# A change to a kernel

A Trainium2 kernel in raw Bass. Each change is traced through the code before it is run; then its result is given, and at the end why.

## The inputs

From the reference program:

~~~python
D_MODEL = 1024
BATCH = 1
SEQ = 256
DEPTH = 2
DEC_BATCH = 8
DEC_SEQ = 8
PAST_LEN = 2048
PAGE_SIZE = 128
D_PLE = 256
N_BRANCH = 4
BRANCH_W = D_MODEL // N_BRANCH
CONV_W = 4
CHUNK = 64
EPS = 1e-6
GDN_H = 4
GDN_DK = 64
GDN_DV = BRANCH_W // GDN_H
GDN_QK = GDN_H * GDN_DK
GDN_CONV_CH = 2 * GDN_QK + BRANCH_W
HG_H = 4
HG_DK = 64
HG_DV = BRANCH_W // HG_H
HG_QK = HG_H * HG_DK
SSD_H = 4
SSD_P = BRANCH_W // SSD_H
SSD_G = 2
SSD_N = 128
SSD_CONV_CH = BRANCH_W + 2 * SSD_G * SSD_N
ML_H = 4
ML_DK = 32
ML_DV = BRANCH_W // ML_H
ML_QK = ML_H * ML_DK
D_FF = ((8 * D_MODEL // 3 + 255) // 256) * 256
N_EXPERTS = 8
TOP_K = 2
N_DENSE = (DEPTH + 1) // 2
N_MOE = DEPTH // 2
IN_SPLITS = (GDN_CONV_CH, GDN_H, GDN_H, BRANCH_W,
             HG_QK, HG_QK, BRANCH_W, BRANCH_W,
             BRANCH_W, SSD_CONV_CH, SSD_H,
             ML_QK, ML_QK, BRANCH_W, ML_H, ML_H, BRANCH_W,
             N_BRANCH * D_MODEL)
N_IN = sum(IN_SPLITS)
F32 = jnp.float32
~~~

The reference program's inputs, by name, type and shape:

~~~text
x_prompt: float32 [1, 256, 1024]
x_sample: float32 [8, 8, 1024]
state_gdn_conv: float32 [2, 8, 3, 768]
state_gdn: float32 [2, 8, 4, 64, 64]
state_hgrn: float32 [2, 8, 4, 64, 64]
state_ssd_conv: float32 [2, 8, 3, 768]
state_ssd: float32 [2, 8, 4, 64, 128]
state_mlstm_c: float32 [2, 8, 4, 32, 64]
state_mlstm_n: float32 [2, 8, 4, 32]
state_mlstm_m: float32 [2, 8, 4]
p_prompt: float32 [2, 1, 256, 256]
p_sample: float32 [2, 8, 8, 256]
g_mix: float32 [2, 1024]
w_in: float32 [2, 1024, 7956]
gdn_conv_w: float32 [2, 4, 768]
gdn_a_log: float32 [2, 4]
gdn_dt_bias: float32 [2, 4]
gdn_norm: float32 [2, 64]
hgrn_lb: float32 [2, 256]
hgrn_norm: float32 [2, 64]
ssd_conv_w: float32 [2, 4, 768]
ssd_conv_b: float32 [2, 768]
ssd_a_log: float32 [2, 4]
ssd_dt_bias: float32 [2, 4]
ssd_d: float32 [2, 4]
ssd_norm: float32 [2, 256]
ml_ig_b: float32 [2, 4]
ml_fg_b: float32 [2, 4]
ml_norm: float32 [2, 64]
w_branch: float32 [2, 4, 256, 1024]
w_out: float32 [2, 1024, 1024]
g_ffn: float32 [2, 1024]
w_ff_gate: float32 [1, 1024, 2816]
w_ff_up: float32 [1, 1024, 2816]
w_ff_down: float32 [1, 2816, 1024]
w_router: float32 [1, 1024, 8]
w_ex_gate: float32 [1, 8, 1024, 2816]
w_ex_up: float32 [1, 8, 1024, 2816]
w_ex_down: float32 [1, 8, 2816, 1024]
w_ple: float32 [2, 256, 1024]
w_ple_gate: float32 [2, 1024, 1024]
g_ple: float32 [2, 1024]
g_final: float32 [1024]
~~~

## The kernel

This version passes the check below. Parts that the changes do not touch are left out, as marked.

~~~python
from contextlib import ExitStack
import numpy as np
import concourse.bass as bass
from concourse import mybir
F32 = mybir.dt.float32
U32 = mybir.dt.uint32
ALU = mybir.AluOpType
ACT = mybir.ActivationFunctionType
AX = mybir.AxisListType
DM, SEQ, NB, DS, DEPTH = 1024, 256, 8, 8, 2
T = SEQ + NB * DS
KT = DM // 128
FF = ((8 * DM // 3 + 255) // 256) * 256
FT = FF // 128
# ... lines 15 to 19 left out
R = 5
SLAB = 8 * 256
XPW = 3 + SEQ + NB * (3 + DS)
PROJ = ["gdn_in0", "gdn_in1", "gdn_in2", "ml_qk", "hg_q", "ssd_in0", "ssd_in1", "ssd_in2", "hg_v", "ml_v",
        "gdn_z", "hg_g", "ssd_z", "hg_f", "ml_o"]
# ... lines 25 to 32 stand in the diff
CAP = 3 * TW
WID = (256, 256, 192)
RND = 9
N_X = 8 * len(WID) + FT // 2
# ... lines 37 to 42 left out
def released(i):
    s, j = divmod(i, 8)
# ... lines 45 to 50 left out
def slot_plan():
    order = sorted(range(NE * N_X), key=lambda n: (n // N_X, released(n % N_X), n % N_X))
    done = {n: k for k, n in enumerate(order)}
# ... lines 54 to 76 left out
        self.sem, self.names, self.count = sem, names.split(), 0
    def at(self, rnd, name):
        return self.sem, rnd * len(self.names) + self.names.index(name) + 1
# ... lines 80 to 83 left out
def trunk_kernel(nc, xT, pT, cst_d, par_d, slabs, xslabs, wsm_d, wr_d, st_conv, st_gdn, st_hg, st_ssd, st_mlc, st_mln, st_mlm,
# ... lines 85 to 87 left out
    with ctx:
        def sb(name, shape, dt=F32):
            return ctx.enter_context(nc.sbuf_tensor(name, shape, dt))
        def sem(name):
            return ctx.enter_context(nc.semaphore(name))
        PJ, Q0, Q1, Q2 = [ctx.enter_context(nc.psum_tensor(n, [128, 2, 512], F32)) for n in ("PJ", "Q0", "Q1", "Q2")]
# ... lines 94 to 98 left out
        BR = sb("BR", [128, 4, 2, T])
        wsm = sb("wsm", [128, KT, 32])
        wr = sb("wr", [128, KT, NE])
        NT = 640
        N_MIX = 11 * NT + 6 * XPW + 12 * T + 4 * NT + 13 * NT
        mix = sb("mix", [128, N_MIX])
# ... lines 105 to 132 left out
        at = [0]
# ... lines 134 to 143 left out
        XROW = pairs(part(NT))
# ... lines 145 to 187 left out
        slab_in = [sem(f"slab_in{i}") for i in range(R)]
        slab_done = sem("slab_done")
# ... lines 190 to 196 left out
        norm_dve = Steps(sem("norm_dve"), "rstd " + " ".join(f"u{i}" for i in range(KT // 2)))
# ... lines 198 to 215 left out
        sd_pe = Steps(sem("sd_pe"), "xtok btok cb " + " ".join(f"k{c}" for c in range(NPB)) + " t1 t2 t3 "
                      + " ".join(f"y{c}" for c in range(NPB)) + " t_0 t_1 y_0 k_0 y_1 k_1 nss")
        sd_act = Steps(sem("sd_act"), "dexp egrow xt btp bts t1 t2 t3 t_0 t_1 osq root")
# ... lines 219 to 222 left out
        ml_dve = Steps(sem("ml_dve"), "m0 " + " ".join(f"sc{c} mm{c}" for c in range(NPB))
                       + " inj scs mms xtk sub min selm sel we0 wpre mt qw wt0 wt kw "
                       + " ".join(f"s{c}" for c in range(NPB)) + " ux dmx drc oo sd sn0 ss on rn2 br")
        gat_pe, prod_pe, gat_act, gat_dve = sem("gat_pe"), sem("prod_pe"), sem("gat_act"), sem("gat_dve")
# ... lines 227 to 232 stand in the diff
        utok_pad = sem("utok_pad")
        dn_dve = sem("dn_dve")
        rt_pe = Steps(sem("rt_pe"), "utok logit rank")
        rt_dve = Steps(sem("rt_dve"), "lg max idx idf d s r w2 oh0 oh1 M ohw comb rk0 rk1 RK cnt flag")
        rt_act = Steps(sem("rt_act"), "utok0 utok1 utok2 e")
        def xpart(n, _a=[0]):
            a = mix[:, _a[0]:_a[0] + n]
            _a[0] += n
            assert _a[0] <= 11 * NT + 6 * XPW + 6 * T
            return a
        hidT = xpart(FT * CAP).rearrange("p (f t) -> p f t", f=FT)
# ... lines 244 to 256 left out
        X_NAMES = ("selw", "sel", "selt_pe", "selt", "xg_pe", "xg", "silu", "hid", "hidt_pe", "hidt", "yg", "scat", "hadd",
                   "slab_done")
        main = {n: sem("x_" + n) for n in X_NAMES}
        over = {n: sem("o_" + n) for n in X_NAMES}
# ... lines 261 to 267 stand in the diff
        def sg(m):
            return sgs[:, m % 8, :] if m % 8 < 4 else (gz, hgv)[m % 8 // 2 - 2][:, m % 2, :]
        assert (KT + 4) * T <= 6 * XPW + 6 * T
        pt = pairs(scr[:, 11 * NT:12 * NT])
        ple0 = 11 * NT + 6 * XPW + 6 * T
# ... lines 273 to 278 stand in the diff
        TOTAL = sum(PER_LAYER)
        ple_slab = [BASE[1] - 4, TOTAL - 4]
        first_x = BASE[1] + N_PROJ + N_GATED + N_OUT + 1
        def xslot(j):
            return ring[:, (first_x + j) % R, :] if j < R else xring[:, j - R, :]
        def xwide(i):
            return 8 * WID[i // 8] if i < 8 * len(WID) else SLAB
        def x_free(n):
            e, i = divmod(X_ORDER[n - RX], N_X)
# ... lines 288 to 291 left out
        def h_tile(k, i):
# ... lines 293 to 296 left out
            return ((gat_dve, 32 * (k // 3) - 8 + i + 1), (out_ev, 8 * (k // 3) + i + 1), (dn_dve, i + 1))[k % 3]
        def prod_bank(i):
            return 1 - i % 2 if i // 8 == 3 else 1
        def slab(n):
            return ring[:, n % R, :].rearrange("p (k c) -> p k c", k=8)
        def slab2(n):
            return ring[:, n % R, :].rearrange("p (k c) -> p k c", k=2)
        block = ctx.enter_context(nc.Block())
        @block.sync
        def _(sp):
            def load(n, src):
                if n >= R:
                    sp.wait_ge(slab_done, n - R + 1)
                sp.dma_start(ring[:, n % R, :], src).then_inc(slab_in[n % R], 16)
            def xsrc(e, i):
                return xslabs[bass.ds(e * N_X + i, 1), :, 0:xwide(i)].rearrange("a p c -> (a p) c")
            def load_expert(e):
                for i in range(N_X):
                    n = e * N_X + i
                    if n < R:
                        sp.wait_ge(slab_done, first_x + n - R + 1)
                    elif n < RX:
                        sp.wait_ge(*norm_pe.at(3 * (DEPTH - 1) + 1, "ss"))
                        sp.wait_ge(ple_ev, 8 * DEPTH)
                    else:
                        sp.wait_ge(main["slab_done"], x_free(n))
                    sp.dma_start(xslot(X_SLOT[n])[:, 0:xwide(i)], xsrc(e, i)).then_inc(main["slab_in"][X_SLOT[n]], 16)
            def load_over(e, c0):
                for i in range(N_X):
                    sp.wait_ge(over["slab_done"], e * N_X + (c0 * N_X + released(i - RO) if i >= RO
                                                             else (c0 - 1) * N_X + released(i - RO + N_X)))
                    sp.dma_start(xslot(i % RO)[:, 0:xwide(i)], xsrc(e, i)).then_inc(over["slab_in"][i % RO], 16)
# ... lines 329 to 340 left out
            with sp.If(sp.value_load(flag[0:1, 0:1], min_val=0, max_val=1)):
                sp.wait_ge(main["slab_done"], (NE + 1) * N_X)
# ... lines 343 to 345 left out
                sp.wait_ge(over["slab_done"], ((GROUPS - 1) * NE + 1) * N_X)
            for n in range(first_x, TOTAL):
                last = max(m for m in range(NE * N_X) if X_SLOT[m] == n - first_x)
                sp.wait_ge(main["slab_done"], N_X + last // N_X * N_X + released(last % N_X))
                load(n, slabs[n])
            for k in range(KT // 2):
                sp.wait_ge(*norm_dve.at(N_NORM - 1, f"u{k}"))
# ... lines 353 to 355 left out
        def _(pool):
            for l in range(DEPTH):
# ... lines 358 to 360 left out
                else:
                    pool.wait_ge(*norm_dve.at(0, "rstd"))
# ... lines 363 to 401 left out
        def _(pe):
            mmul = nc.tensor.matmul
            def take(n):
                pe.wait_ge(slab_in[n % R], 16 * (n // R + 1))
# ... lines 406 to 412 left out
            def u_ready(norm, k):
                if norm is not None and k % 2 == 0:
                    pe.wait_ge(*norm_dve.at(norm, f"u{k // 2}"))
            def linear(n, j, out, rhs, k0=0, k1=KT, start=True, stop=True, norm=None):
                w = slab(n)
                for k in range(k0, k1):
                    u_ready(norm, k)
                    last = mmul(out, w[:, k - k0, j * 128:(j + 1) * 128], rhs[:, k, :],
                                start=(start and k == k0), stop=(stop and k == k1 - 1))
                return last
# ... lines 423 to 435 left out
            for l in range(DEPTH):
# ... lines 437 to 441 left out
                def proj(k):
                    for i in range(tile[0], tile[0] + k):
# ... lines 444 to 448 left out
                        linear(n0 + i // 2, i % 2, PJ[:, i % 2, 0:T], u, norm=None if i else 3 * l)\
                            .then_inc(slab_done if i % 2 else proj_pe, 1)
# ... lines 451 to 453 left out
                def logits(k):
                    for i in range(ltile[0], ltile[0] + k):
                        n, t = i // 8, i % 8
                        m = 40 * l + i
                        if i == 0:
                            pe.wait_ge(proj_ev, 2 * N_PROJ * (l + 1))
# ... lines 460 to 463 left out
                        linear(first_slab[n] + t // 2, t % 2, PJ[:, 0, 0:T], u).then_inc(gat_pe, 1)
                    ltile[0] += k
                def ple_logit(n4, t):
# ... lines 467 to 470 left out
                    linear(n4 + t // 2, t % 2, PJ[:, t % 2, 0:T], u, norm=None if t else 3 * l + 2)\
                        .then_inc(slab_done if t % 2 else gat_pe, 1)
                def ple_products(n):
                    pe.wait_ge(ple_in, 16 * (l + 1))
                    take(n)
                    for t in range(KT):
                        if t >= 2:
                            pe.wait_ge(ple_ev, 8 * l + t - 1)
# ... lines 479 to 481 left out
                        last.then_inc(slab_done if t == KT - 1 else ple_pe, 1)
                def products(k):
                    for i in range(ptile[0], ptile[0] + k):
# ... lines 485 to 498 left out
                        last.then_inc(slab_done if t % 2 else prod_pe, 2 if t == 7 else 1)
# ... lines 500 to 803 left out
                for q in range(2):
                    for i in range(2):
                        mmul(Q2[LN[i], q, SEQ:T], ONES[LN[i], 0:64], WT[LN[i], q, SEQ:T], start=True, stop=False)
                    for b in range(NB):
                        cols = slice(SEQ + DS * b, SEQ + DS * (b + 1))
                        for i in range(2):
                            last = mmul(Q2[LN[i], q, cols], stn[LN[i], q, b:b + 1].to_broadcast([64, 64]), QW[LN[i], q, cols],
# ... lines 811 to 832 left out
                n2 = n0 + N_PROJ + N_GATED
                pe.wait_ge(gat_dve, 32 * l + 24)
                for s in range(N_OUT):
                    take(n2 + s)
                    for j in range(2):
# ... lines 838 to 840 left out
                        linear(n2 + s, j, PJ[:, j, 0:T], merged).then_inc(slab_done if j else out_pe, 1)
                        if s or j:
                            norm_tile(3 * l + 1, 2 * s + j - 1)
                norm_tile(3 * l + 1, KT - 1)
# ... lines 845 to 872 stand in the diff
                    norm_tile(3 * l + 2, KT - 2)
                    norm_tile(3 * l + 2, KT - 1)
                def gather(x, e, c0, bank):
                    pe.wait_ge(x["sel"], e + (c0 + 1))
                    for k in range(KT):
                        for t, (t0, t1) in enumerate(TT):
# ... lines 879 to 881 left out
                def ready(x, e, c0, i):
                    if x is main:
                        n = e * N_X + i
                        pe.wait_ge(x["slab_in"][X_SLOT[n]], 16 * X_TURN[n])
                        return xslot(X_SLOT[n])
                    per = N_X // RO
                    pe.wait_ge(x["slab_in"][i % RO], e * (16 * per) + 16 * ((c0 - 1) * per + i // RO + 1))
                    return xslot(i % RO)
                def half_round(x, e, c0, r, up, bank):
                    s, a = divmod(r, 3)
                    w = WID[s]
                    wb = ready(x, e, c0, 8 * s + up)[:, 0:8 * w].rearrange("p (k c) -> p k c", k=KT)
                    wa = ready(x, e, c0, 8 * s + 2 + 2 * a + up)[:, 0:8 * w].rearrange("p (k c) -> p k c", k=KT)
                    out = (Q0, Q1)[bank][:, up, 0:w]
# ... lines 896 to 899 left out
                    last.then_inc(x["slab_done"], 2 if a == 2 else 1)
                def hid_turn(x, e, c0, r, bank):
                    s, a = divmod(r, 3)
                    pe.wait_ge(x["hid"], e * RND + (c0 * RND + r + 1))
                    pe.wait_ge(x["hidt"], e * RND + (c0 * RND + r - 1))
                    nc.tensor.transpose(PJ[:, bank, 0:128], hidr[:, bank, 0:128], ID)
                    w = 128 if s < 2 else 64
                    nc.tensor.transpose(PJ[0:w, bank, 128:256], hidr[:, bank, 128:128 + w], ID).then_inc(x["hidt_pe"], 1)
                def down(x, e, c0, bank):
# ... lines 909 to 911 left out
                    for d in range(FT // 2):
                        w = ready(x, e, c0, 8 * len(WID) + d).rearrange("p (r c) -> p r c", r=2)
                        for r in range(2):
# ... lines 915 to 917 left out
                            for q in range(3):
                                cols = slice(256 * q, 256 * q + 256)
                                first, end = f == 0, f == FT - 1
# ... lines 921 to 923 left out
                        last.then_inc(x["slab_done"], 1)
# ... lines 925 to 936 left out
                def start(x):
# ... lines 938 to 941 left out
                    pe.sem_inc(x["slab_done"], N_X)
                def experts():
                    gather(main, 0, 1, 0)
                    for e in range(NE):
                        for r in range(RND):
# ... lines 947 to 951 left out
                            pe.wait_ge(main["hid"], e * RND + RND + r - 1)
# ... lines 953 to 960 left out
                        if e < NE - 1:
                            pe.wait_ge(main["hid"], e * RND + RND + RND - 1)
# ... lines 963 to 968 left out
                def expert_over(e, c0):
# ... lines 970 to 972 left out
                    for r in range(RND):
                        pe.wait_ge(over["hid"], e * RND + (c0 * RND + r - 1))
# ... lines 975 to 986 left out
                else:
                    for t, (t0, t1) in enumerate(TT):
                        if t == 1:
                            pe.wait_ge(ple_ev, 8 * (l + 1))
# ... lines 991 to 1029 left out
        def _(act):
# ... lines 1031 to 1045 left out
            def norm(k):
# ... lines 1047 to 1059 left out
            def conv_act(l, g, c):
                m = (2 * l + g) * 6 + c
                act.wait_ge(conv_tap, 8 * (m + 1))
                av(C6[g][:, c, :], cacc[g][:, m % 2, :], ACT.Silu).then_inc(conv_silu, 1)
# ... lines 1064 to 1074 left out
            for l in range(DEPTH):
# ... lines 1076 to 1085 left out
                def proj(k):
                    for i in range(tile[0], tile[0] + k):
# ... lines 1088 to 1091 left out
                        else:
                            act.wait_ge(slab_done, BASE[l] + i // 2 + 1)
# ... lines 1094 to 1115 left out
                def logits(k):
                    for i in range(ltile[0], ltile[0] + k):
# ... lines 1118 to 1120 left out
                        else:
                            act.wait_ge(slab_done, ple_slab[l] + (i - 32) // 2 + 1)
# ... lines 1123 to 1126 left out
                        av(sg(m), PJ[:, i % 2 if i >= 32 else 0, 0:T], ACT.Sigmoid).then_inc(gat_act, 1)
# ... lines 1128 to 1155 left out
                for m, Q in ((0, Q0), (1, Q2), (2, Q0)):
# ... lines 1157 to 1159 left out
                    av(GR[m], Q[:, :, 0:T], ACT.Copy).then_inc(*gp_act.did(l, f"gr{m}"))
# ... lines 1161 to 1285 left out
                n3 = BASE[l] + N_PROJ + N_GATED + N_OUT + 1
                for t in range(KT):
                    if t == KT - 1:
                        act.wait_ge(slab_done, n3)
                    else:
                        act.wait_ge(ple_pe, 7 * l + t + 1)
                    av(plep[:, t, :], Q1[:, t % 2, 0:T], ACT.Copy).then_inc(ple_ev, 1)
# ... lines 1293 to 1295 left out
                def silu(x, e, c0, r, bank):
                    w = WID[r // 3]
                    act.wait_ge(x["slab_done"], e * N_X + (c0 * N_X + gate_done(r)))
                    act.wait_ge(x["hid"], e * RND + (c0 * RND + r - 1))
                    av(sgx[:, bank, 0:w], (Q0, Q1)[bank][:, 0, 0:w], ACT.Silu).then_inc(x["silu"], 1)
# ... lines 1301 to 1315 left out
                def take_y(x, e, c0, bank):
                    act.wait_ge(x["slab_done"], e * N_X + (c0 * N_X + N_X))
# ... lines 1318 to 1346 left out
                def expert_over(e, c0):
# ... lines 1348 to 1350 left out
                        if r:
                            take_hid(over, e, c0, r - 1, (r - 1) % 2)
                    take_hid(over, e, c0, RND - 1, 0)
                    take_y(over, e, c0, 0)
# ... lines 1355 to 1364 stand in the diff
                        av(utok[0:t1 - t0, t, :].rearrange("p (a c) -> p a c", a=2), (Q0, Q1, Q2)[t][0:t1 - t0, :, :], ACT.Copy)\
                            .then_inc(*rt_act.did(0, f"utok{t}"))
                    act.wait_ge(*rt_dve.at(0, "d"))
                    av(rt[:, :, 24:25], rt[:, :, 24:25], ACT.Exp).then_inc(*rt_act.did(0, "e"))
# ... lines 1369 to 1376 left out
                norm(3 * l + 2)
# ... lines 1378 to 1386 left out
        def _(dve):
            v = nc.vector
            v.memset(warm[:, :], 1.0).then_inc(warm_set, 1)
            def norm(k):
                dve.wait_ge(*norm_act.at(k, "root"))
                v.reciprocal(rstd[:, :], rstd[:, :]).then_inc(*norm_dve.did(k, "rstd"))
                dve.wait_ge(*norm_dve.at(k, "rstd"))
                l = min(k // 3, DEPTH - 1)
                g = pr(l, "g_final" if k == N_NORM - 1 else ("g_mix", "g_ffn", "g_ple")[k % 3])
                for i in range(KT):
                    last = v.scalar_tensor_tensor(out=u[:, i, :], in0=h[:, i, :], scalar=g[:, i:i + 1], in1=rstd[:, :],
                                                  op0=ALU.mult, op1=ALU.mult)
                    if i % 2:
                        last.then_inc(*norm_dve.did(k, f"u{i // 2}"))
# ... lines 1401 to 1406 left out
            v.tensor_tensor(lbt[:, 1:3, :], lb, lbt[:, 0:1, :].to_broadcast([128, 2, 2]), ALU.subtract).then_inc(*setup_dve.did(0, "sub"))
            dve.wait_ge(*setup_dve.at(0, "sub"))
            dve.wait_ge(*setup_act.at(0, "exp"))
            v.tensor_tensor(lbt[:, 5, :], lbt[:, 3, :], lbt[:, 4, :], ALU.add).then_inc(*setup_dve.did(0, "sum"))
# ... lines 1411 to 1416 left out
            v.tensor_scalar(lbv[:, :, 1, :], lbv[:, :, 0, :], -1.0, 1.0, ALU.mult, ALU.add).then_inc(*setup_dve.did(0, "lb"))
# ... lines 1418 to 1421 left out
            for l in range(DEPTH):
# ... lines 1423 to 1437 left out
                def conv(g, c):
# ... lines 1439 to 1441 left out
                    dve.wait_ge(proj_ev, 2 * N_PROJ * l + 2 * PROJ.index("ssd_in0" if g else "gdn_in0") + c + 1)
# ... lines 1443 to 1446 left out
                    v.tensor_scalar(ap_, XP[:, c, 0:SEQ], cw[:, c, 0:1], cb[:, c:c + 1], ALU.mult, ALU.add).then_inc(conv_tap, 1)
                    v.tensor_scalar(as_, samp[:, c, :, 0:DS], cw[:, c, 0:1], cb[:, c:c + 1], ALU.mult, ALU.add).then_inc(conv_tap, 1)
                    for j in range(1, 4):
                        dve.wait_ge(conv_tap, 8 * m + 2 * j - 1)
                        v.scalar_tensor_tensor(out=ap_, in0=XP[:, c, j:j + SEQ], scalar=cw[:, c, j:j + 1], in1=ap_,
                                               op0=ALU.mult, op1=ALU.add).then_inc(conv_tap, 1)
                        dve.wait_ge(conv_tap, 8 * m + 2 * j)
                        v.scalar_tensor_tensor(out=as_, in0=samp[:, c, :, j:j + DS], scalar=cw[:, c, j:j + 1], in1=as_,
                                               op0=ALU.mult, op1=ALU.add).then_inc(conv_tap, 1)
# ... lines 1456 to 1463 left out
                def products(k, dst=merged):
                    for i in range(ptile[0], ptile[0] + k):
# ... lines 1466 to 1469 left out
                        if n == 4:
                            dve.wait_ge(ple_ev, 8 * l + t + 1)
                        elif t % 2 == 0:
                            dve.wait_ge(prod_pe, 16 * l + i // 2 + 1)
                        else:
                            dve.wait_ge(slab_done, n1 + t // 2 + 1)
                        if n == 0:
                            v.tensor_tensor(dst[:, t, :], sg(m), PJ[:, prod_bank(i), 0:T], ALU.mult).then_inc(gat_mul, 1)
                        else:
                            v.tensor_tensor(sg(m), sg(m), plep[:, t, :] if n == 4 else PJ[:, prod_bank(i), 0:T], ALU.mult).then_inc(gat_mul, 1)
# ... lines 1480 to 1482 left out
                            v.tensor_tensor(dst[:, t, :], dst[:, t, :], sg(m), ALU.add).then_inc(gat_dve, 1)
# ... lines 1484 to 1491 left out
                v.tensor_tensor(smb[:, :, :, :], SMP, gb.unsqueeze(3).to_broadcast([128, 5, 2, NBLK]), ALU.add).then_inc(*gp_dve.did(l, "smb"))
# ... lines 1493 to 1501 left out
                v.tensor_scalar(u1, e_, 1.0, None, ALU.add).then_inc(*gp_dve.did(l, "u1"))
                dve.wait_ge(*gp_dve.at(l, "u1"))
                v.tensor_scalar(d, u1, -1.0, None, ALU.add).then_inc(*gp_dve.did(l, "d"))
# ... lines 1505 to 1509 left out
                v.tensor_tensor(d, d, z, ALU.add).then_inc(*gp_dve.did(l, "dz"))
                dve.wait_ge(*gp_dve.at(l, "dz"))
                v.tensor_tensor(ln, ln, z, ALU.add).then_inc(*gp_dve.did(l, "lz"))
# ... lines 1513 to 1519 left out
                v.scalar_tensor_tensor(out=spi, in0=spi, scalar=0.0, in1=ln, op0=ALU.max, op1=ALU.add).then_inc(*gp_dve.did(l, "sp"))
# ... lines 1521 to 1535 left out
                v.tensor_tensor(XROW, Q2[:, :, 0:T], GR[2], ALU.subtract).then_inc(*gp_dve.did(l, "xrow"))
                dve.wait_ge(*gp_dve.at(l, "xrow"))
                def decay(steps, D, m):
                    v.tensor_tensor(bt(D), bt(GR[m]), bcol(gcol(gt, 0, m)), ALU.subtract).then_inc(*steps.did(l, "dsub"))
# ... lines 1540 to 1542 left out
                def decay_mask(steps, act_, D):
                    dve.wait_ge(*act_.at(l, "dexp"))
                    v.tensor_tensor(D, D, TRIM.unsqueeze(1).to_broadcast([128, 2, T]), ALU.mult).then_inc(*steps.did(l, "D"))
                    dve.wait_ge(*steps.at(l, "D"))
                def norm_gate(steps, act_, o, rn, w_, z_, br):
# ... lines 1548 to 1554 left out
                    v.tensor_tensor(BR[:, br], o, rn, ALU.mult).then_inc(*steps.did(l, "br"))
# ... lines 1556 to 1650 left out
                v.tensor_tensor(UU[:, :, SEQ:T], SV[:, :, SEQ:T], Q2[:, :, 0:64], ALU.subtract).then_inc(*gd_dve.did(l, "us"))
# ... lines 1652 to 1654 left out
                dve.wait_ge(proj_ev, 2 * N_PROJ * (l + 1))
# ... lines 1656 to 1681 left out
                for n in range(11):
# ... lines 1683 to 1695 left out
                    if n:
# ... lines 1697 to 1701 left out
                        v.tensor_reduce(ATT[:, q, tk(b)], MA.rearrange("p j t -> p t j"), AX.X, ALU.add).then_inc(*hg_dve.did(l, f"r{n}"))
# ... lines 1703 to 1770 left out
                def sample_max():
                    first = XROW[:, :, SEQ::DS]
                    v.tensor_tensor(first, first, stmm[:, :, :], ALU.max).then_inc(*ml_dve.did(l, "inj"))
# ... lines 1774 to 1778 left out
                    v.tensor_tensor(mms[:, :, :], MR[:, :, ends], GR[2][:, :, ends], ALU.add).then_inc(*ml_dve.did(l, "mms"))
                    dve.wait_ge(*ml_dve.at(l, "mms"))
                def end_weights():
                    v.tensor_tensor(xtk[:, :, :], smb[:, 3, :, :], gcol(gt, 0, 2), ALU.subtract).then_inc(*ml_dve.did(l, "xtk"))
                    dve.wait_ge(*ml_dve.at(l, "xtk"))
                    v.tensor_tensor(bt(WPRE), bcol(xtk[:, :, :]), bt(MR), ALU.subtract).then_inc(*ml_dve.did(l, "sub"))
# ... lines 1785 to 1787 left out
                    v.tensor_tensor(msel[:, :, :], MR[:, :, ends], BM.unsqueeze(1).to_broadcast([128, 2, NB]), ALU.mult).then_inc(*ml_dve.did(l, "selm"))
                    dve.wait_ge(*ml_dve.at(l, "selm"))
                    v.tensor_reduce(wend[:, :, NPB:NBLK], msel[:, :, :], AX.X, ALU.add).then_inc(*ml_dve.did(l, "sel"))
                    dve.wait_ge(*ml_dve.at(l, "sel"))
                    v.tensor_tensor(wend[:, :, 0:NPB], xtk[:, :, 0:NPB], MR[:, :, BL - 1:SEQ:BL], ALU.subtract)
                    v.tensor_tensor(wend[:, :, NPB:], xtk[:, :, NPB:], wend[:, :, NPB:], ALU.subtract).then_inc(*ml_dve.did(l, "we0"))
                    dve.wait_ge(*ml_dve.at(l, "we0"))
                for c in range(NPB):
# ... lines 1796 to 1801 left out
                    v.tensor_tensor(mm[:, c + 1, :], MR[:, :, e0], GR[2][:, :, e0], ALU.add).then_inc(*ml_dve.did(l, f"mm{c}"))
# ... lines 1803 to 1811 left out
                v.tensor_tensor(WIN[:, :, SEQ:T].rearrange("p q (b t) -> p q b t", b=NB), stmm[:, :, :].unsqueeze(3).to_broadcast([128, 2, NB, DS]),
                                MR[:, :, SEQ:T].rearrange("p q (b t) -> p q b t", b=NB), ALU.subtract).then_inc(*ml_dve.did(l, "wpre"))
                dve.wait_ge(*ml_dve.at(l, "wpre"))
                v.tensor_tensor(EMT, MR, GR[2], ALU.add).then_inc(*ml_dve.did(l, "mt"))
# ... lines 1816 to 1831 left out
                v.tensor_tensor(Y[:, :, BL:], Y[:, :, BL:], Q0[:, :, BL:T], ALU.add).then_inc(*sd_dve.did(l, "y1"))
# ... lines 1833 to 1855 left out
                v.tensor_tensor(WT, WT, TRIM.unsqueeze(1).to_broadcast([128, 2, T]), ALU.mult).then_inc(*ml_dve.did(l, "wt0"))
# ... lines 1857 to 1881 left out
                v.tensor_tensor(stn[:, :, :], stn[:, :, :], Q2[:, :, 400:400 + NB], ALU.add).then_inc(*ml_dve.did(l, "ss"))
# ... lines 1883 to 1887 left out
                for t in range(8):
                    if t % 2 == 0:
                        dve.wait_ge(out_pe, 4 * l + t // 2 + 1)
                    else:
                        dve.wait_ge(slab_done, BASE[l] + N_PROJ + N_GATED + t // 2 + 1)
# ... lines 1893 to 1900 stand in the diff
                                               CB[:, t, bass.ds(i, 1)] if weighted else None, ALU.is_equal,
                                               *([ALU.mult] if weighted else []))
                    last.then_inc(x[name], 1)
                def product(x, e, c0, r, bank):
                    w = WID[r // 3]
                    dve.wait_ge(x["silu"], e * RND + (c0 * RND + r + 1))
                    dve.wait_ge(x["slab_done"], e * N_X + (c0 * N_X + up_done(r)))
                    dve.wait_ge(x["hidt_pe"], e * RND + (c0 * RND + r - 1))
                    v.tensor_tensor(hidr[:, bank, 0:w], sgx[:, bank, 0:w], (Q0, Q1)[bank][:, 1, 0:w], ALU.mult).then_inc(x["hid"], 1)
                def add_y(x, e, c0, t):
                    dve.wait_ge(x["scat"], e * KT + (c0 * KT + t + 1))
                    v.tensor_tensor(h[:, t, :], h[:, t, :], Q2[:, t % 2, 0:T], ALU.add).then_inc(x["hadd"], 1)
                def start(x):
                    dve.sem_inc(x["hid"], RND)
# ... lines 1915 to 1933 left out
                def expert_over(e, c0, turn0):
# ... lines 1935 to 1937 left out
                    choose(selw, e + turn0, over, "selw", True)
                    for r in range(RND):
                        product(over, e, c0, r, r % 2)
                    for t in range(KT):
# ... lines 1942 to 1956 stand in the diff
                    OH = [rt[:, :, 40:48], rt[:, :, 48:56]]
                    M, CM = rt[:, :, 28:36], rt[:, :, 56:64]
                    def did(name, ins):
                        ins.then_inc(*rt_dve.did(0, name))
# ... lines 1961 to 1963 left out
                    v.tensor_copy(rt[:, 0:2, 0:8], PJ[:, 0, 0:16].rearrange("p (t e) -> p t e", t=2))
                    v.tensor_copy(rt[0:64, 2, 0:8], PJ[0:64, 0, 16:24])
# ... lines 1966 to 1973 left out
                    did("d", v.tensor_tensor(rt[:, :, 24:25], MX[:, :, 1:2], MX[:, :, 0:1], ALU.subtract))
                    dve.wait_ge(*rt_act.at(0, "e"))
                    did("s", v.tensor_scalar(rt[:, :, 25:26], rt[:, :, 24:25], 1.0, None, ALU.add))
                    did("r", v.reciprocal(rt[:, :, 26:27], rt[:, :, 25:26]))
                    did("w2", v.tensor_tensor(rt[:, :, 27:28], rt[:, :, 24:25], rt[:, :, 26:27], ALU.mult))
                    for c in range(2):
                        did(f"oh{c}", v.tensor_tensor(OH[c], IOTA[:, 0:8].unsqueeze(1).to_broadcast([128, 3, 8]),
                                                      IX[:, :, c:c + 1].to_broadcast([128, 3, 8]), ALU.is_equal))
                    did("M", v.tensor_tensor(M, OH[0], OH[1], ALU.add))
                    v.tensor_tensor(OH[0], OH[0], rt[:, :, 26:27].to_broadcast([128, 3, 8]), ALU.mult)
                    did("ohw", v.tensor_tensor(OH[1], OH[1], rt[:, :, 27:28].to_broadcast([128, 3, 8]), ALU.mult))
                    for g in range(GROUPS + 1):
                        last = v.tensor_tensor(CB[:, :, 8 * g:8 * g + 8], OH[0], OH[1], ALU.add)
                    did("comb", last)
# ... lines 1988 to 1990 left out
                    v.scalar_tensor_tensor(out=CM[:, 0:2, :], in0=PJ[:, 1, 0:16].rearrange("p (t e) -> p t e", t=2), scalar=1.0,
                                           in1=M[:, 0:2, :], op0=ALU.add, op1=ALU.mult)
                    did("rk0", v.scalar_tensor_tensor(out=CM[0:64, 2, :], in0=PJ[0:64, 1, 16:24], scalar=1.0, in1=M[0:64, 2, :],
                                                      op0=ALU.add, op1=ALU.mult))
# ... lines 1995 to 2090 left out
        at = [1024 * s + 256 * a for a in range(4)]
# ... lines 2092 to 2102 left out
    for s, k0, k1 in DOWN:
# ... lines 2104 to 2181 left out
~~~

## The check

Each version is built for the chip and then run in the instruction-level simulator with its race detector on. The run must end, and the outputs must be finite and agree with the reference within bounds. A version can fail by a data race, a semaphore race, a deadlock, NaN or inf, wrong values, a read of memory that it has not written, or a refusal by the build. The simulator fills memory that was never written with NaN and refuses most reads of bytes that still belong to an earlier tile.

## Change 1, to the kernel above

~~~diff
--- before.py
+++ after.py
@@ -25,8 +25,8 @@
 N_PROJ = len(PROJ)
 N_GATED = 4 * 5
 N_OUT = 4
-DOWN = [(0, 0, 8), (0, 8, 15), (0, 15, 22), (1, 0, 8), (1, 8, 15), (1, 15, 22), (2, 0, 8), (2, 8, 15), (2, 15, 22),
-        (3, 0, 6), (3, 6, 12), (3, 12, 17), (3, 17, 22)]
+DOWN = [(s, k0, min(k0 + 8, FT)) for s in range(4) for k0 in range(0, FT, 8)]
+HT = T // 2
 N_FF = 2 * (FF // 256) + len(DOWN)
 CH = FF // 256
 TW = 32
@@ -227,6 +227,7 @@
         out_pe = sem("out_pe")
         out_ev = sem("out_ev")
         ff_act, ff_dve = sem("ff_act"), sem("ff_dve")
+        w_sums, u_sums, h_sums, combined, wino = sem("w_sums"), sem("u_sums"), sem("h_sums"), sem("combined"), sem("wino")
         gat_mul, warm_set = sem("gat_mul"), sem("warm_set")
         ple_pe, ple_ev = sem("ple_pe"), sem("ple_ev")
         pads = Steps(sem("pads"), "zero")
@@ -261,7 +262,6 @@
         main["slab_in"] = [sem(f"x_slab_in{i}") for i in range(RX)]
         over["slab_in"] = [sem(f"o_slab_in{i}") for i in range(RO)]
         hid = mix[:, 0:FT * T].rearrange("p (f t) -> p f t", f=FT)
-        ffs = mix[:, FT * T:(FT + 4) * T].rearrange("p (r f t) -> p r f t", r=2, f=2)
         gat0 = 11 * NT
         merged = mix[:, gat0:gat0 + KT * T].rearrange("p (k t) -> p k t", k=KT)
         sgs = mix[:, gat0 + KT * T:gat0 + (KT + 4) * T].rearrange("p (k t) -> p k t", k=4)
@@ -273,6 +273,19 @@
         plep = mix[:, ple0:ple0 + KT * T].rearrange("p (k t) -> p k t", k=KT)
         sqh = scr[:, KT * T:2 * KT * T].rearrange("p (k t) -> p k t", k=KT)
         xring0 = ple0 + KT * T
+        free_a, free_b, free_c = FT * T, xring0, N_MIX - 13 * NT + 2 * KT * T
+        wsum = [mix[:, o:o + 2048].rearrange("p (a j c) -> p a j c", a=4, j=4) for o in (free_b, free_a)]
+        half = HT * FT // 2
+        hsum = [mix[:, o:o + half].rearrange("p (j t) -> p j t", t=HT) for o in (free_a + 2048, free_b + 2048, free_c)]
+        ffs = [mix[:, o:o + 2 * T].rearrange("p (f t) -> p f t", f=2) for o in (free_b + 2048 + half, N_MIX - 2 * T)]
+        brf = BR[:, :, :, :].rearrange("p a q t -> p (a q t)")
+        usum = [brf[:, 640 * i:640 * (i + 1)].rearrange("p (j t) -> p j t", t=HT) for i in range(3)]
+        comb = brf[:, 1920:1920 + 4 * HT].rearrange("p (i t) -> p i t", i=4)
+        GATE_BANKS, UP_BANKS = (Q0[:, 0, :], Q0[:, 1, :], Q2[:, 1, :]), (PJ[:, 0, :], PJ[:, 1, :], Q2[:, 0, :])
+        DOWN_BANKS = ((Q1[:, 0, :], Q1[:, 1, :], Q2[:, 1, :]), UP_BANKS)
+        def quarters(x, j0, j1):
+            even, odd = x[:, 2 * j0:2 * j1:2, :], x[:, 2 * j0 + 1:2 * j1:2, :]
+            return even[:, :, 0:HT], even[:, :, HT:T], odd[:, :, 0:HT], odd[:, :, HT:T]
         xring = mix[:, xring0:xring0 + (RX - R) * SLAB].rearrange("p (r c) -> p r c", r=RX - R)
         PER_LAYER = [N_PROJ + N_GATED + N_OUT + n + 5 for n in (N_FF, 0)]
         BASE = [0, PER_LAYER[0]]
@@ -845,28 +858,50 @@
                 ple_products(n2 + N_OUT)
                 n3 = n2 + N_OUT + 1
                 def swiglu(n3):
-                    for c in range(CH):
-                        for up in range(2):
-                            n = n3 + 2 * c + up
-                            take(n)
-                            Q = ((Q0, Q1), (PJ, Q2))[c % 2][up]
-                            if c >= 2 and not up:
-                                pe.wait_ge(ff_dve, c - 1)
-                            if c == 0 and up:
-                                pe.wait_ge(ple_ev, 8 * (l + 1))
-                            for j in range(2):
-                                last = linear(n, j, Q[:, j, 0:T], u, norm=None if c or up or j else 3 * l + 1)
-                            last.then_inc(slab_done, 1)
-                    pe.wait_ge(ff_dve, CH)
+                    def seven(i, banks, x, sums, j0, j1, norm, ready):
+                        n = n3 + i
+                        take(n)
+                        w, ws = slab(n), wsum[i % 2]
+                        b11, t3, b21, b22 = quarters(x, j0, j1)
+                        t1, t2, t4 = [a[:, j0:j1, :] for a in sums]
+                        a, b, c = banks
+                        first, end = j0 == 0, 2 * j1 == x.shape[1]
+                        def run(out, opens, closes, lhs, rhs, odd=None):
+                            for j in range(j1 - j0):
+                                if odd is not None:
+                                    u_ready(norm, 2 * j)
+                                last = mmul(out, lhs(j), rhs[:, j, :], start=(opens and first and j == 0),
+                                            stop=(closes and end and j == j1 - j0 - 1))
+                            return last
+                        run(a[:, 0:HT], True, False, lambda j: w[:, 2 * j, 0:128], b11, 0)
+                        run(a[:, HT:T], False, False, lambda j: w[:, 2 * j + 1, 0:128], b21, 1)
+                        pe.wait_ge(w_sums, 4 * i + 1)
+                        pe.wait_ge(*ready(1))
+                        run(b[:, HT:T], True, False, lambda j: ws[:, 0, j, :], t1)
+                        pe.wait_ge(w_sums, 4 * i + 2)
+                        pe.wait_ge(*ready(2))
+                        run(b[:, T:T + HT], False, False, lambda j: ws[:, 2, j, :], t3)
+                        pe.wait_ge(w_sums, 4 * i + 3)
+                        pe.wait_ge(*ready(3))
+                        run(a[:, T:T + HT], False, True, lambda j: ws[:, 1, j, :], t2)
+                        pe.wait_ge(w_sums, 4 * i + 4)
+                        run(c[:, 0:HT], True, True, lambda j: ws[:, 3, j, :], b22)
+                        pe.wait_ge(*ready(4))
+                        run(b[:, 0:HT], False, True, lambda j: w[:, 2 * j + 1, 128:256], t4).then_inc(slab_done, 1)
+                    for i in range(2 * CH):
+                        if i >= 2:
+                            pe.wait_ge(combined, i - 1)
+                        seven(i, (GATE_BANKS, UP_BANKS)[i % 2], u, usum, 0, KT // 2, None if i else 3 * l + 1,
+                              lambda k: (u_sums, k))
+                    pe.wait_ge(ple_ev, 8 * (l + 1))
                     for d, (s, k0, k1) in enumerate(DOWN):
-                        n = n3 + FT + d
-                        take(n)
-                        Q = (PJ, Q2)[s % 2]
-                        if k0 == 0 and s >= 2:
-                            pe.wait_ge(dn_dve, 2 * s - 2)
-                        for j in range(2):
-                            last = linear(n, j, Q[:, j, 0:T], hid, k0, k1, start=(k0 == 0), stop=(k1 == FT))
-                        last.then_inc(slab_done, 1)
+                        pe.wait_ge(ff_dve, k1 // 2)
+                        if k0 == 0:
+                            if s < 2:
+                                pe.wait_ge(combined, 2 * CH - 1 + s)
+                            else:
+                                pe.wait_ge(dn_dve, 2 * s - 2)
+                        seven(2 * CH + d, DOWN_BANKS[s % 2], hid, hsum, k0 // 2, k1 // 2, None, lambda k: (ff_dve, k1 // 2))
                         if s and k0 == 0:
                             norm_tile(3 * l + 2, 2 * s - 2)
                             norm_tile(3 * l + 2, 2 * s - 1)
@@ -1355,10 +1390,8 @@
                     take_sel(over, e, c0)
                 if l == 0:
                     for c in range(CH):
-                        act.wait_ge(slab_done, n3 + 2 * c + 1)
-                        if c >= 2:
-                            act.wait_ge(ff_dve, c - 1)
-                        av(ffs[:, c % 2], (Q0, PJ)[c % 2][:, :, 0:T], ACT.Silu).then_inc(ff_act, 1)
+                        act.wait_ge(combined, 2 * c + 1)
+                        av(ffs[c % 2], ffs[c % 2], ACT.Silu).then_inc(ff_act, 1)
                 else:
                     act.wait_ge(*rt_pe.at(0, "utok"))
                     for t, (t0, t1) in enumerate(TT):
@@ -1893,8 +1926,24 @@
                     last = v.tensor_tensor(h[:, t, :], h[:, t, :], PJ[:, t % 2, 0:T], ALU.add).then_inc(out_ev, 1)
                 dve.wait_ge(out_ev, 8 * l + 8)
                 dve.sem_inc(h_done, 1)
+                n3 = BASE[l] + N_PROJ + N_GATED + N_OUT + 1
+                def sums(i):
+                    n = n3 + i
+                    dve.wait_ge(slab_in[n % R], 16 * (n // R + 1))
+                    if i >= 2:
+                        dve.wait_ge(slab_done, n - 1)
+                    p = 4 if i < 2 * CH else (DOWN[i - 2 * CH][2] - DOWN[i - 2 * CH][1]) // 2
+                    w, ws = slab(n), wsum[i % 2][:, :, 0:p, :]
+                    even, odd = w[:, 0:2 * p:2, :], w[:, 1:2 * p:2, :]
+                    v.tensor_tensor(ws[:, 0], even[:, :, 128:256], odd[:, :, 128:256], ALU.add).then_inc(w_sums, 1)
+                    v.tensor_tensor(ws[:, 2], even[:, :, 0:128], even[:, :, 128:256], ALU.subtract).then_inc(w_sums, 1)
+                    dve.wait_ge(w_sums, 4 * i + 1)
+                    v.tensor_tensor(ws[:, 1], ws[:, 0], even[:, :, 0:128], ALU.subtract).then_inc(w_sums, 1)
+                    dve.wait_ge(w_sums, 4 * i + 3)
+                    v.tensor_tensor(ws[:, 3], odd[:, :, 0:128], ws[:, 1], ALU.subtract).then_inc(w_sums, 1)
+                if l == 0:
+                    sums(0)
                 norm(3 * l + 1)
-                n3 = BASE[l] + N_PROJ + N_GATED + N_OUT + 1
                 def choose(out, i, x, name, weighted):
                     for t, (t0, t1) in enumerate(TT):
                         last = v.tensor_scalar(out[:, t, :], IOTA[:, 0:CAP], RK[:, t, bass.ds(i, 1)],
@@ -1942,15 +1991,72 @@
                         add_y(over, e, c0, t)
                     dve.wait_ge(over["hadd"], e * KT + (c0 * KT + KT))
                 if l == 0:
-                    for c in range(CH):
-                        dve.wait_ge(ff_act, c + 1)
-                        dve.wait_ge(slab_done, n3 + 2 * c + 2)
-                        v.tensor_tensor(hid[:, 2 * c:2 * c + 2, :], ffs[:, c % 2], (Q1, Q2)[c % 2][:, :, 0:T], ALU.mult).then_inc(ff_dve, 1)
-                    for t in range(8):
-                        if t % 2 == 0:
-                            last_d = max(d for d, x in enumerate(DOWN) if x[0] == t // 2)
-                            dve.wait_ge(slab_done, n3 + FT + last_d + 1)
-                        v.tensor_tensor(h[:, t, :], h[:, t, :], (PJ, Q2)[t // 2 % 2][:, t % 2, 0:T], ALU.add).then_inc(dn_dve, 1)
+                    done = [0]
+                    def token_sums(x, sums_, j0, j1, sem_, at_):
+                        b11, b12, b21, b22 = quarters(x, j0, j1)
+                        t1, t2, t4 = [a[:, j0:j1, :] for a in sums_]
+                        v.tensor_tensor(t1, b12, b11, ALU.subtract).then_inc(sem_, 1)
+                        v.tensor_tensor(b12, b22, b12, ALU.subtract).then_inc(sem_, 1)
+                        dve.wait_ge(sem_, at_ + 1)
+                        v.tensor_tensor(t2, b22, t1, ALU.subtract).then_inc(sem_, 1)
+                        dve.wait_ge(sem_, at_ + 3)
+                        return v.tensor_tensor(t4, b21, t2, ALU.subtract)
+                    def middle(banks):
+                        a, b, c = banks
+                        v.tensor_copy(comb[:, 3, :], a[:, 0:HT]).then_inc(wino, 1)
+                        done[0] += 1
+                        dve.wait_ge(wino, done[0])
+                        v.tensor_tensor(comb[:, 2, :], comb[:, 3, :], a[:, T:T + HT], ALU.add).then_inc(wino, 1)
+                        done[0] += 1
+                        dve.wait_ge(wino, done[0])
+                        v.tensor_tensor(comb[:, 0:2, :], b[:, HT:T + HT].rearrange("p (i t) -> p i t", i=2),
+                                        comb[:, 2:3, :].to_broadcast([128, 2, HT]), ALU.add).then_inc(wino, 1)
+                        done[0] += 1
+                    def combine(i, banks, out):
+                        a, b, c = banks
+                        dve.wait_ge(slab_done, n3 + i + 1)
+                        middle(banks)
+                        v.tensor_tensor(out[:, 0, 0:HT], comb[:, 3, :], a[:, HT:T], ALU.add)
+                        dve.wait_ge(wino, done[0])
+                        v.tensor_tensor(out[:, 0, HT:T], comb[:, 0, :], c[:, 0:HT], ALU.add)
+                        v.tensor_tensor(out[:, 1, :].rearrange("p (i t) -> p i t", i=2), b[:, 0:T].rearrange("p (i t) -> p i t", i=2),
+                                        comb[:, 1:2, :].to_broadcast([128, 2, HT]), ALU.add).then_inc(combined, 1)
+                    def combine_h(s):
+                        a, b, c = DOWN_BANKS[s % 2]
+                        dve.wait_ge(slab_done, n3 + 2 * CH + 3 * s + 3)
+                        middle(DOWN_BANKS[s % 2])
+                        x, y = h[:, 2 * s, :], h[:, 2 * s + 1, :].rearrange("p (i t) -> p i t", i=2)
+                        v.tensor_tensor(x[:, 0:HT], x[:, 0:HT], a[:, 0:HT], ALU.add).then_inc(wino, 1)
+                        done[0] += 1
+                        dve.wait_ge(wino, done[0] - 1)
+                        v.tensor_tensor(x[:, HT:T], x[:, HT:T], comb[:, 0, :], ALU.add).then_inc(wino, 1)
+                        done[0] += 1
+                        v.tensor_tensor(y, y, comb[:, 1:2, :].to_broadcast([128, 2, HT]), ALU.add).then_inc(wino, 1)
+                        done[0] += 1
+                        dve.wait_ge(wino, done[0] - 1)
+                        v.tensor_tensor(x[:, 0:HT], x[:, 0:HT], a[:, HT:T], ALU.add)
+                        v.tensor_tensor(x[:, HT:T], x[:, HT:T], c[:, 0:HT], ALU.add).then_inc(dn_dve, 1)
+                        dve.wait_ge(wino, done[0])
+                        v.tensor_tensor(y, y, b[:, 0:T].rearrange("p (i t) -> p i t", i=2), ALU.add).then_inc(dn_dve, 1)
+                    dve.wait_ge(*norm_dve.at(3 * l + 1, f"u{KT // 2 - 1}"))
+                    token_sums(u, usum, 0, KT // 2, u_sums, 0).then_inc(u_sums, 1)
+                    sums(1)
+                    for i in range(2 * CH):
+                        c, up = divmod(i, 2)
+                        if i:
+                            sums(i + 1)
+                        combine(i, (GATE_BANKS, UP_BANKS)[up], hid[:, 2 * c:2 * c + 2, :] if up else ffs[c % 2])
+                        if up:
+                            dve.wait_ge(combined, i + 1)
+                            dve.wait_ge(ff_act, c + 1)
+                            v.tensor_tensor(hid[:, 2 * c:2 * c + 2, :], hid[:, 2 * c:2 * c + 2, :], ffs[c % 2], ALU.mult).then_inc(h_sums, 1)
+                            dve.wait_ge(h_sums, 4 * c + 1)
+                            token_sums(hid, hsum, c, c + 1, h_sums, 4 * c + 1).then_inc(ff_dve, 1)
+                    for d in range(len(DOWN)):
+                        if d + 1 < len(DOWN):
+                            sums(2 * CH + d + 1)
+                        if d % 3 == 2:
+                            combine_h(d // 3)
                     dve.wait_ge(dn_dve, 8)
                 else:
                     LG, MX, IX = rt[:, :, 0:8], rt[:, :, 8:16], rt[:, :, 16:24]
~~~

### Trace

1. Hunks in order:
   - `DOWN` becomes 4 x (0:8, 8:16, 16:22), 12 entries, and `HT` = 160.
   - Five new semaphores.
   - The old `ffs` goes. New views of `mix` and `BR` come in, with three bank triples and `quarters`.
   - PE `swiglu` is rewritten around `seven`.
   - ACT silu runs in place on `ffs`.
   - DVE gains `sums`, with `sums(0)` ahead of the norm.
   - DVE's FFN is rewritten with `token_sums`, `middle`, `combine` and `combine_h`.

2. Constants. T = 320, FT = 22, CH = 11, and N_FF = 22 + 12 = 34 against 35 before. `BASE`, `first_x` and `ple_slab` are derived from it, and host packing iterates `DOWN`. No printed line keeps a literal 13 for the number of `DOWN` entries. The last entry of each group has 6 rows, so p = 3, and `j1` = 11 gives `2 * j1 == x.shape[1]`.

3. Is the algebra right? With A as the weight quarters:
   - `ws[:,0]` = A21+A22, `ws[:,2]` = A11-A21, `ws[:,1]` = S1-A11, `ws[:,3]` = A12-S2.
   - t1 = B12-B11, t3 = B22-B12 (in place over b12), t2 = B22-t1, t4 = B21-t2.
   - Bank a holds P1, P2, P6. Bank b holds P4 at 0:160, P5 at 160:320, P7 at 320:480. Bank c holds P3.
   - `middle` gives comb3 = P1, comb2 = P1+P6, comb0 = comb2+P5, comb1 = comb2+P7.
   - Outputs are P1+P2, comb0+P3, comb1+P4 and comb1+P5.

   These are the four products of the Winograd form; t4 has the reversed sign and P4 is added accordingly.

4. Do three groups in one bank clear each other? Only `a[:, 0:HT]` and `b[:, HT:T]` (and c alone) pass `opens` True, and only at j0 == 0, j == 0. The Trainium skill on PSUM says a first matmul clears the bits of the whole bank, and later groups in disjoint columns then overwrite and afterwards accumulate. The a order is 0:160, 160:320, 320:480; the b order is 160:320, 320:480, 0:160. The opener comes first in each. A bank needs at most 480 of 512 words. Down slabs 2 and 3 of a group open nothing, so sums continue.

5. Space in `mix`. XPW = 347, N_MIX = 7040+2082+3840+2560+8320 = 23842, `ple0` = 11042, `xring0` = 13602.
   - `wsum[1]` 7040:9088, `hsum[0]` 9088:10848, below plep at 11042.
   - `wsum[0]` 13602:15650, `hsum[1]` 15650:17410, `ffs[0]` 17410:18050.
   - `hsum[2]` 20642:22402, `ffs[1]` 23202:23842.

   If `scr` is the final 13*NT part, which `free_c` implies, `sqh` is 18082:20642 and `pt` 22562:23202. None of them meets the new views. `scr`'s definition and other users of its first 2560 columns are left out.

6. Is `wsum[0]` free at `sums(0)`? DVE has by then waited on `out_pe`/`slab_done` of the out projection and `out_ev`, which follow every earlier PE read in program order. ACT's gating work fed those products. Only unseen pool lines could object. `usum` and `comb` fill BR columns 0:2560 exactly, after the mixer products have been consumed.

7. Weight-sum handshakes. For i = 0, increments run ws0→1, ws2→2, ws1→3, ws3→4; PE waits 1, 2, 3, 4 before index 0, 2, 1, 3. For i = 12 these are 49 to 52. DVE waits 4i+1 before reading ws0 and 4i+3 before reading ws1. Reuse of `wsum[i % 2]` waits `slab_done` n-1, which is slab i-2 finished. Can SP overwrite the slab while DVE reads it? PE waits 4i+4 before the run that increments `slab_done`, so no.

8. Token sums. `u_sums` 1..4 mark t1, t3, t2, t4, matching `ready(1..4)`. PE's early reads of u take columns 0:160 while DVE writes even tiles' 160:320, so they are disjoint; b22 is only read. For hid, the multiply gives `h_sums` 4c+1, then 4c+2..4c+4, then `ff_dve` c+1; the t4 wait at 4c+4 covers t1, t3 and t2. Down entry k1 = 8 waits `ff_dve` 4, k1 = 16 waits 8, k1 = 22 waits 11.

9. Bank reuse.
   - Gate uses Q0 both banks and Q2 bank 1; up uses PJ both and Q2 bank 0. Trip i waits `combined` i-1, the combine of i-2.
   - Down s = 0 needs Q1 (`ple_ev` 8) and Q2 bank 1 (`combined` 21, gate 20). s = 1 waits 22. s = 2 waits `dn_dve` 2, s = 3 waits 4; the last PSUM read of a group carries the second `dn_dve` increment.
   - i = 1 now opens PJ and Q2 before `ple_ev`, but PJ's readers finished before the norm that `u_ready` covers.

   The bank of `norm_tile` is left out. The old down used PJ and Q2, and `ple_products` writes Q1 immediately after a norm, so Q0 is the bank consistent with the passing code. At d = 3 PE already has `combined` 22, so Q0 is drained.

10. Deadlock? `sums(0)` needs slab n3, whose load needs only the first out slab done. Trip i = 1 runs `sums(2)`, needing slab i = 0 finished, before `combine(1)`. Trip 21 runs `sums(22)`. In the down loop d = 2 runs `sums(25)`, needing entry d = 1 done, then `combine_h(0)`. PE at d = 3 has its sums and `combined` 22; `norm_tile` 0 and 1 then wait on `dn_dve` 1 and 2 through ACT. At d = 9, `dn_dve` 4 comes from `combine_h(1)` after `sums(28)`. Nothing closes a cycle.

11. Same-engine read-after-write on DVE. Is the in-place h safe? With D increments after `middle`, `combine_h` waits D before comb0/comb1, D+2 before adding to x again, D+3 before adding to y again. `middle` waits before each dependent read. `combine` of up is waited with `combined` i+1 before the multiply, and `ff_act` c+1 orders ACT's silu, which itself waits `combined` 2c+1. `wino` gains three per `middle`, and three more in `combine_h`, as `done` counts.

12. Legality: each DVE instruction has at most one PSUM input, outputs are fp32, slices such as `b[:, HT:T + HT]` split as 2 x 160, and matmul outputs are 160 columns in one bank.

13. Weighing: the riskiest new access is the early `wsum[0]` write into reused scratch, closed by the out-projection waits as far as the lines show. Next is the in-place t3 over u, closed by `ready(2)`. No fault was found, so the forecast is that the version passes, with the unseen scratch users and the bank of `norm_tile` as the remaining doubt.

Verdict before the run: it passes the check (chance of passing: 80 in 100).

### Result

The version passed the check. It also gave the right result on a Trainium2 chip.

## Why change 1 passed

A near version failed with a data race:

~~~text
RaceCondition: Single-core race (core 0)
READ(u) without proper synchronization with prior op WRITE(u) which is DVE instruction #462, but this READ is only synchronized with DVE instructions through #461.
Prior Instruction I-22311 : DVE TensorScalarPtr wait:S[norm_dve]>=6 out=[dt.float32@u_set:[[2560, 128], [1, 320]]] in=[dt.float32@h_set:[[2560, 128], [1, 320]], dt.float32@par_set+8:[[234, 128], [1, 1]], dt.float32@rstd_set:[[320, 128], [1, 320]]] op0=AluOpType.mult reverse0=False op1=AluOpType.mult reverse1=False apply_transpose=False is_tensor_scalar_addr=False is_scalar_tensor_tensor=True is_tensor_tensor_scan=False negate_second_output=False 
[cut]
~~~

From that version to this one (the hunks that bear on the fault; one other is left out):

~~~diff
--- before.py
+++ after.py
@@ -2038,4 +2039,5 @@
                         dve.wait_ge(wino, done[0])
                         v.tensor_tensor(y, y, b[:, 0:T].rearrange("p (i t) -> p i t", i=2), ALU.add).then_inc(dn_dve, 1)
+                    dve.wait_ge(*norm_dve.at(3 * l + 1, f"u{KT // 2 - 1}"))
                     token_sums(u, usum, 0, KT // 2, u_sums, 0).then_inc(u_sums, 1)
                     sums(1)
~~~

The easiest break is DVE reading its own fresh `u`. `norm(3 * l + 1)` writes the eight tiles of `u`, and soon afterwards `token_sums(u, usum, 0, KT // 2, u_sums, 0)` reads them on DVE. The added line closes this: `dve.wait_ge(*norm_dve.at(3 * l + 1, f"u{KT // 2 - 1}"))`. `norm_dve` has five names, so for k = 1 `rstd` is 6 and `u3` is 10. The increment to 10 is carried by the last tile's write.

The near version lacked that wait. Its message names a DVE write waiting on `S[norm_dve]>=6`, with `out` at the start of `u_set`: the write of tile 0. The reader was synchronized only through #461, likely the `rstd` reciprocal. The part of the message shown does not print the reader. It is likely the t1 subtract, `v.tensor_tensor(t1, b12, b11, ALU.subtract)`, since DVE's last wait on `norm_dve` was then 6, while PE waits for `u0`, which is 7.

The rule comes from the message, and the Trainium skill's Vector engine page agrees that issue order and the DRAIN do not make a same-engine read-after-write safe. Whether the near version would read stale data on a chip is not run.

The trace in hindsight. The forecast was right. The decisive line was missed, though: step 11 asks about "Same-engine read-after-write on DVE" and tests `comb`, `h` and `hid`, but not `u`. Step 8 checks only PE's side of `u`, and step 13 closes the in-place t3 with `ready(2)`, which orders PE's read of t3 and not DVE's read of freshly written `u`. The wait for `norm_dve` 10 does that.

Recounted and standing: the `mix` offsets, `w_sums` 49 to 52, `combined` 21 and 22, the `slab_done` waits and the `wino` totals. Steps 5, 6, 9 and 10 rest partly on left-out lines (`scr` users, pool, `norm_tile`). The pass settles those doubts for this version.

To carry over. When a change makes the Vector engine read a tensor that the same engine has just written, find the Vector engine's own wait or explicit drain that covers the last write, here the wait for `norm_dve` 10; waits held by the Tensor engine's readers do not by themselves cover it.
